# A change to a kernel

A Trainium2 kernel in Tile. Each change is traced through the code before it is run; then its result is given, and at the end why.

## The inputs

From the reference program:

~~~python
D_MODEL = 2048
BATCH = 1
SEQ = 256
DEPTH = 2
N_A_LAYERS = DEPTH // 2
N_B_LAYERS = DEPTH - N_A_LAYERS
SSM_WIDTH = D_MODEL // 2
SSM_GROUP = 16
SSM_GROUPS = SSM_WIDTH // SSM_GROUP
SSM_STATE = 64
DT_MIN = 0.001
DT_MAX = 0.1
N_HEADS = 16
HEAD_DIM = 128
N_KV_HEADS = 4
HEADS_PER_KV = N_HEADS // N_KV_HEADS
ATTN_WIDTH = N_HEADS * HEAD_DIM
KV_WIDTH = N_KV_HEADS * HEAD_DIM
N_BRANCH = 3
CMP_BLOCK = 32
CMP_STRIDE = 16
SEL_BLOCK = 64
N_SELECT = 16
WINDOW = 512
Q_BLOCK = 64
B_IN_WIDTH = ATTN_WIDTH * (1 + N_BRANCH) + N_BRANCH * N_HEADS
LN_EPS = 1e-5
DEEPNORM_ALPHA = (2 * DEPTH) ** 0.25
DEEPNORM_BETA = (8 * DEPTH) ** -0.25
MASK_VALUE = -1e30
FORCE_SCORE = 1e6
N_RET_HEADS = D_MODEL // (2 * HEAD_DIM)
N_NA_HEADS = D_MODEL // (2 * HEAD_DIM)
N_DIFF_HEADS = D_MODEL // (2 * HEAD_DIM)
N_X_HEADS = 4
X_HEAD_DIM = 128
N_MEM = 256
GRID_W = 64
NA_WIN_ROWS = 8
NA_WIN_COLS = 16
RET_CHUNK = 128
ATTN_BLOCK = 128
FFN_HIDDEN = -((-8 * D_MODEL) // (3 * 256)) * 256
def setup_inputs(seed=0):
    out = dict(first_inputs(seed))
    for name, value in second_inputs(seed + 1).items():
        if name != "x":
            out[name + "_2"] = value
    return out
def setup_inputs(seed=0):
    import zlib
    import numpy as np
    out = dict(_drawn_inputs(seed))
    spreads = {}
    factors = {'a_lam_re': 64.0,
     'a_lam_im': 48.056,
     'a_log_dt': 50.376,
     'a_b_re': 64.0,
     'a_b_im': 64.0,
     'a_c_re': 64.0,
     'a_c_im': 64.0,
     'a_b_glu': 8.0,
     'cmp_pos_k': 8.0,
     'cmp_pos_v': 8.0,
     'norm_xattn_g_2': 8.0,
     'norm_mem_g_2': 8.0,
     'norm_ffn_g_2': 2.766,
     'ret_out_g_2': 5.851,
     'na_q_g_2': 8.0,
     'na_k_g_2': 8.0,
     'na_rpb_2': 3.428,
     'diff_q_g_2': 7.781,
     'diff_k_g_2': 5.177,
     'lambda_k2_2': 3.317,
     'diff_out_g_2': 5.717,
     'xq_g_2': 8.0,
     'xk_g_2': 8.0}
    for name, (base, spread) in spreads.items():
        noise = np.random.default_rng([zlib.crc32(name.encode()), seed]).standard_normal(out[name].shape)
        drawn = base * np.exp(spread * noise) if base else spread * noise
        out[name] = jnp.asarray(drawn.astype(out[name].dtype))
    for name, factor in factors.items():
        out[name] = (out[name] * factor).astype(out[name].dtype)
    return out
~~~

## The kernel

This version passes the check below. Parts that the changes do not touch are left out, as marked.

~~~python
import math
from collections import deque
from contextlib import ExitStack
import numpy as np
import concourse.bass as bass
import concourse.tile as tile
from concourse import mybir
F32 = mybir.dt.float32
F32R = mybir.dt.float32r
AF = mybir.ActivationFunctionType
ALU = mybir.AluOpType
AX = mybir.AxisListType
NEG = -1e30
BIG = 3.0e38
SCALE = 128 ** -0.5
ALPHA = 4 ** 0.25
LN_EPS = 1e-5
RMS_EPS = 1e-6
LAM_INIT = 0.8 - 0.6 * math.exp(-0.3 * 1)
HID = 5632
GAINS = ["mix0", "mix1", "xat0", "xat1",
         "mem0", "mem1", "ffn0", "ffn1"]
HGAINS = ["na_q", "na_k", "xq0", "xq1", "xk0", "xk1", "dq", "dk", "ret", "do0", "do1"]
N_SLOT = 20
N_HALF = 19
F_FROM, F_MAX = 3, 6
DENSE_FROM = 300.0
class Ev:
    __slots__ = ("on", "t")
    def __init__(self):
        self.on = False
        self.t = 0.0
    def set(self, t):
        self.on = True
        self.t = t
class Slot:
    __slots__ = ("i", "t")
    def __init__(self, i, t):
        self.i = i
        self.t = t
class Arena:
    def __init__(self, pool, prefix, n):
        self.pool, self.prefix = pool, prefix
        self.free = deque(range(n))
        self.count = 0
    def get(self, shape, dtype=F32):
        i = self.free.popleft()
        self.count += 1
        t = self.pool.tile(shape, dtype, name=f"{self.prefix}{i}_{self.count}",
                           tag=f"{self.prefix}{i}", bufs=1)
        return Slot(i, t)
    def put(self, s):
        s.t = None
        self.free.append(s.i)
class Task:
    __slots__ = ("gen", "wake")
    def __init__(self, gen, wake):
        self.gen, self.wake = gen, wake
class Block:
    def __init__(self, src, kc, kpc=4, kph=2, ncols=512, done=None, start=None, gain=None,
                 order=None):
        self.order = order or list(range(kc))
        self.src, self.kc, self.kpc, self.kph, self.ncols = src, kc, kpc, kph, ncols
        self.done, self.start, self.gain = done, start, gain
        self.kt = kc * kpc
        self.narrow = 2 * ncols <= 128
class Lhs:
    def __init__(self):
        self.hi, self.lo = [None, None], [None, None]
        self.slots = [[], []]
        self.kev = [[Ev() for _ in range(8)] for _ in range(2)]
        self.rstd = [None, None]
        self.rev = [Ev(), Ev()]
        self.users = 0
        self.left = [0, 0]
    def set(self, t, k, n, e):
        for i in range(k // 2, (k + n) // 2):
            self.kev[t][i].set(e)
    def at(self, t, k, n):
        evs = self.kev[t][k // 2:(k + n) // 2]
        return max(e.t for e in evs) if all(e.on for e in evs) else None
class Stage:
    def __init__(self, lhs, blocks, lag=4, wcap=10, rawcap=3, held=99, head=0, busy=3.0):
        self.lhs, self.blocks, self.lag, self.wcap, self.rawcap, self.held = lhs, blocks, lag, wcap, rawcap, held
        self.head, self.busy = head, busy
        lhs.users += 1
class Half:
    __slots__ = ("stage", "blk", "first", "last", "chunk", "part", "k0", "slot", "free", "ready", "stage_end")
class Builder:
    def __init__(self, ctx, tc, d, out):
# ... lines 91 to 93 left out
        self.cp = ctx.enter_context(tc.tile_pool(name="const", bufs=1))
        self.stp = ctx.enter_context(tc.tile_pool(name="stat", bufs=1))
        self.slots = Arena(ctx.enter_context(tc.tile_pool(name="slots", bufs=1)), "s", N_SLOT)
        self.halves = Arena(ctx.enter_context(tc.tile_pool(name="halves", bufs=1)), "h", N_HALF)
        self.accp = ctx.enter_context(tc.tile_pool(name="acc", bufs=3, space=bass.MemoryType.PSUM))
        self.banks = Arena(ctx.enter_context(
            tc.tile_pool(name="side", bufs=1, space=bass.MemoryType.PSUM)), "p", 5)
        self.drp = ctx.enter_context(tc.tile_pool(name="scr", bufs=1, space=bass.MemoryType.DRAM))
# ... lines 102 to 108 left out
        self.bubble = self.moved = 0.0
        self.cold, self.pe_hist, self.pe_win, self.pe_act = True, deque(), 0, 0.0
    @staticmethod
    def n(ap):
        r = 1
        for s in ap.shape[1:]:
            r *= s
        return r
    def A(self, out, in_, func, scale=1.0, bias=None, accum=None, after=0.0):
        kw = {}
        c = (0.19 if self.pe > DENSE_FROM else 0.1) + 0.000833 * self.n(out)
        if bias is not None:
            kw["bias"] = bias
            c += 0.09
        if accum is not None:
            kw["accum_out"] = accum
            c += 0.09
        if not isinstance(scale, float):
            c += 0.09
        self.nc.scalar.activation(out=out, in_=in_, func=func, scale=scale, **kw)
        self.act = self.last = max(self.act, after, self.pe) + c
        return self.act
    def _v(self, out, after, per=0.00104, base=0.08):
        self.dve = self.last = max(self.dve, after, self.pe) + base + self.more + per * self.n(out)
        return self.dve
    def tt(self, out, a, b, op, after=0.0):
        self.nc.vector.tensor_tensor(out=out, in0=a, in1=b, op=op)
        return self._v(out, after)
    def ts(self, out, a, s1, op0, s2=None, op1=None, after=0.0):
        if s2 is None:
            self.nc.vector.tensor_scalar(out=out, in0=a, scalar1=s1, scalar2=None, op0=op0)
        else:
            self.nc.vector.tensor_scalar(out=out, in0=a, scalar1=s1, scalar2=s2, op0=op0, op1=op1)
        return self._v(out, after)
    def stt(self, out, a, s, b, op0, op1, after=0.0):
        self.nc.vector.scalar_tensor_tensor(out=out, in0=a, scalar=s, in1=b, op0=op0, op1=op1)
        return self._v(out, after, base=0.08 + self.more)
    def cp_(self, out, a, after=0.0):
        self.nc.vector.tensor_copy(out=out, in_=a)
        return self._v(out, after)
    def red(self, out, a, op, negate=False, after=0.0):
        if negate:
            self.nc.vector.tensor_reduce(out=out, in_=a, axis=AX.X, op=op, negate=True)
        else:
            self.nc.vector.tensor_reduce(out=out, in_=a, axis=AX.X, op=op)
        return self._v(a, after)
    def rec(self, out, a, after=0.0):
        self.nc.vector.reciprocal(out=out, in_=a)
        return self._v(out, after, per=0.0083)
    def ms(self, out, v, after=0.0):
        self.nc.vector.memset(out, v)
        return self._v(out, after, per=0.0005)
    def rsqrt(self, out, a, after=0.0):
        n = self.n(out)
        self.nc.gpsimd.tensor_tensor(out=out, in0=a, in1=self.nhalf[:, 0:n], op=ALU.pow)
        self.pool = max(self.pool, after, self.pe) + 0.4 + 0.16 * n
        return self.pool
    def dma(self, out, in_, after=0.0, eng="sp"):
# ... lines 167 to 180 left out
    def mm(self, out, lhsT, rhs, start, stop, after=0.0):
        self.nc.tensor.matmul(out, lhsT=lhsT, rhs=rhs, start=start, stop=stop, skip_group_check=True)
        n, m = self.n(rhs) / 2400.0, self.n(lhsT) / 1200.0
        if rhs.dtype == F32R:
            self._pe(after, max(n, m) + (0.0134 if self.pe > DENSE_FROM else 0.0025), n)
        else:
            self._pe(after, 2 * max(2 * n, m) + 0.005, 4 * n)
    def tr(self, out, in_, after=0.0):
        self.nc.tensor.transpose(out, in_, self.ident)
        self._pe(after, 0.112, 0.107)
    def _pe(self, after, c, held):
# ... lines 192 to 201 left out
        elif t > 3.413 and sum(y - max(x, t - 3.413) for x, y in h) < 0.25 * 3.413:
            self.cold = True
            self.pe_win, self.pe_act = int(t / 3.413) , 0.0
        f = 2 if self.cold else 1
# ... lines 206 to 209 left out
    def more(self):
        return 0.07 if self.pe > DENSE_FROM else 0.0
    def calm(self, x=2.0):
        while self.dve > self.pe + x:
            yield self.dve - x
    def stat(self, n=16):
        self.nstat += 1
        return self.stp.tile([128, n], F32, name=f"st{self.nstat}", tag=f"st{n}", bufs=32)
    def slot(self, shape, dtype=F32):
        while len(self.slots.free) <= max(0, self.main_min - self.main_held):
            yield self.pe + 0.3
        return self.slots.get(shape, dtype)
    def half(self, k, shape=(128, 512)):
        while len(self.halves.free) < k:
            yield self.pe + 0.3
        return [self.halves.get(list(shape)) for _ in range(k)]
    def bank(self):
        while not self.banks.free:
            yield self.pe + 0.3
        return self.banks.get([128, 512])
    def wait(self, ev):
        if not ev.on:
            yield ev
        if ev.t > self.pe:
            yield ev.t
    def spawn(self, gen, wake=0.0):
        self.tasks.append(Task(gen, wake))
    def pump(self):
        moved, end = True, self.pe + 0.9
        while moved:
            moved = False
            for tk in list(self.tasks):
# ... lines 242 to 249 left out
                except StopIteration:
                    self.tasks.remove(tk)
                moved = True
                if self.pe > end:
                    return
    @staticmethod
    def where(g):
        r = []
        while g is not None:
            r.append(f"{g.__name__}:{g.gi_frame.f_lineno}")
            g = g.gi_yieldfrom
        return ">".join(r)
    def idle(self):
# ... lines 263 to 275 left out
        if t - self.moved > 300:
            raise RuntimeError(f"stuck at {self.pos}, {len(self.slots.free)} slots, {len(self.halves.free)} halves, "
                               f"{len(self.banks.free)} banks, {[self.where(tk.gen) for tk in self.tasks]}")
        self.pe = t
        self.pump()
# ... lines 281 to 301 left out
    def load_raw(self):
        blk, c = self.chunks[self.raw_next]
        s = self.slots.get([128, blk.kpc, blk.ncols])
        self.main_held += 1
        src = blk.src[blk.order[c]].rearrange("p (k n) -> p k n", k=blk.kpc)
# ... lines 307 to 314 left out
    def split(self):
# ... lines 316 to 319 left out
        w = s.t[:, h.part * blk.kph:(h.part + 1) * blk.kph, :]
        h.slot = self.slots.get([128, 2, blk.kph, blk.ncols], F32R)
        h.free = True
        self.main_held += 1
        if blk.gain is None:
# ... lines 325 to 337 left out
    def prefetch(self):
        st = self.hs[min(self.pos[1], len(self.hs) - 1)].stage
        while True:
            moved = False
            if (self.raw_next < len(self.chunks) and len(self.raw) < st.rawcap
                    and len(self.slots.free) > self.reserve and self.main_held < st.held):
                self.load_raw()
                moved = True
            if self.split_next < len(self.hs):
                out = self.split_next - self.pos[1]
                ahead = self.split_next - self.pos[0]
                h = self.hs[self.split_next]
                if (h.chunk in self.raw and out < st.wcap and (self.main_held < st.held or ahead < 2)
# ... lines 351 to 353 left out
                    self.split()
                    moved = True
            if not moved:
                return
    def ensure(self, i):
        while self.split_next <= i:
            h = self.hs[self.split_next]
            if h.chunk in self.raw:
                if self.slots.free:
                    self.split()
                    continue
            elif self.slots.free:
                self.load_raw()
                continue
            self.idle()
    def slot_run(self, t):
# ... lines 370 to 373 left out
        if h.first:
            self.pe = max(self.pe, self.acc_free.pop(0))
            self.nacc = getattr(self, "nacc", 0) + 1
            self.acc[t] = self.accp.tile([128, 512], F32, name=f"acc{self.nacc}", tag="acc")
# ... lines 378 to 410 left out
    def acc_done(self):
        self.acc_free.append(self.last)
# ... lines 413 to 457 left out
def row_bcast(ap, n, off=0):
    return bass.AP(tensor=ap.tensor, offset=ap.offset + off, ap=[[0, 128], [1, n]])
def g4(ap):
    return ap.rearrange("p (a b) -> p a b", a=4)
def tr_split(B, srcs, hi, lo, gain=None, bias=None, after=0.0):
# ... lines 463 to 480 left out
    else:
# ... lines 482 to 484 left out
        B.A(hi, v, AF.Copy, after=e)
        e = B.tt(lo, v, hi.bitcast(F32), ALU.subtract, after=B.act)
    B.banks.put(ps)
    return e
def lhs_alloc(B, lhs, t, kt):
    if kt > 8:
        a = yield from B.slot([128, kt, 128], F32R)
        b = yield from B.slot([128, kt, 128], F32R)
        lhs.slots[t] = [a, b]
        lhs.hi[t], lhs.lo[t] = a.t, b.t
    else:
        a = yield from B.slot([128, 2, kt, 128], F32R)
        lhs.slots[t] = [a]
        lhs.hi[t], lhs.lo[t] = a.t[:, 0], a.t[:, 1]
def split_cols(B, lhs, t, k, v, after=0.0):
    hi, lo = lhs.hi[t][:, k:k + 4], lhs.lo[t][:, k:k + 4]
    e = B.A(hi, v, AF.Copy, after=after)
    e = B.tt(lo, v, hi.bitcast(F32), ALU.subtract, after=e)
    lhs.set(t, k, 4, e)
    return e
def lhs_from(B, lhs, t, src, kt, gain=None, bias=None):
    yield from lhs_alloc(B, lhs, t, kt)
    e = 0.0
    for k in range(0, kt, 4):
        c = [src[:, (k + i) * 128:(k + i + 1) * 128] for i in range(4)]
        e = yield from tr_split(B, c, lhs.hi[t][:, k:k + 4], lhs.lo[t][:, k:k + 4],
                                None if gain is None else [gain[:, k + i:k + i + 1] for i in range(4)],
                                None if bias is None else [bias[:, k + i:k + i + 1] for i in range(4)])
        lhs.set(t, k, 4, e)
        yield B.pe
    return e
# ... lines 516 to 530 left out
def head_norm(B, acc, t, rstd, gain, dst, ev=None):
# ... lines 532 to 547 left out
def tr_plain(B, src, dst, scale=1.0):
    ps = yield from B.bank()
    for h in range(4):
        B.tr(ps.t[:, h * 128:(h + 1) * 128], src[:, h * 128:(h + 1) * 128])
    if isinstance(dst, list):
        for h in range(4):
            B.A(dst[h], ps.t[:, h * 128:(h + 1) * 128], AF.Copy, scale=scale)
    else:
        B.A(dst, g4(ps.t), AF.Copy, scale=scale)
    B.banks.put(ps)
def plain_heads(B, acc, rstd, dst, scale=1.0, ev=None):
    qs, = yield from B.half(1)
    e = B.A(qs.t, acc, AF.Copy, scale=rstd)
    B.acc_done()
    yield e
    yield from tr_plain(B, qs.t, dst, scale)
    B.halves.put(qs)
    if ev is not None:
        ev.set(B.act)
def rows_out(B, acc, dst, rstd, ev=None):
    e = B.A(dst, acc, AF.Copy, scale=rstd)
    B.acc_done()
    if ev is not None:
        ev.set(e)
    return
    yield
def probs_T(B, i, p, pT, nk):
# ... lines 575 to 583 left out
    else:
        e = B.cp_(pT[:, 0:w], bk.t[:, 0:w])
    B.banks.put(bk)
    return e
def attend(B, qT, kT, nk, masks, v, sums, cols=False, norm=None):
# ... lines 589 to 593 left out
    def scaled(i, e):
        B.rec(sums[:, 4 + 2 * i:6 + 2 * i], sums[:, 2 * i:2 * i + 2], after=e)
        for h in range(2):
            o = p[i].t[:, h * 256:h * 256 + nk]
            e = B.ts(o, o, sums[:, 4 + 2 * i + h:5 + 2 * i + h], ALU.mult)
        return e
    for i in range(2):
        bk = yield from B.bank()
        for h in range(2):
            B.mm(bk.t[:, h * 256:h * 256 + nk], qT(2 * i + h), kT(2 * i + h), True, True)
        e = 0.0
        if norm is not None:
            n, en = norm
            c = slice(2 * i, 2 * i + 2)
            B.red(st[:, c], bk.t[:, 0:2 * nk].rearrange("p (h s) -> p h s", h=2), ALU.max, negate=True)
            em = B.tt(st[:, 4 + 2 * i:6 + 2 * i], st[:, c], n[:, c], ALU.mult, after=en)
        for h in range(2):
# ... lines 611 to 615 left out
            else:
# ... lines 617 to 619 left out
                e = B.A(o, o, AF.Exp, scale=-1.0, bias=st[:, j:j + 1], accum=sums[:, j:j + 1], after=e)
        B.banks.put(bk)
        if cols and norm is not None:
            e = scaled(i, e)
# ... lines 624 to 633 left out
    ob = yield from B.bank()
    first = True
    for h in range(4):
        for k in range(kt):
# ... lines 638 to 645 left out
def s5_load(B, S):
# ... lines 647 to 650 left out
    S.cm = yield from B.slot([128, 2, 64, 16])
    S.have_cm = True
    t = 0.0
    for i, nm in enumerate(("lam_re", "lam_im", "log_dt")):
# ... lines 655 to 658 left out
        B.dma(getattr(B, nm), d[nm], eng="pool")
# ... lines 660 to 662 left out
        B.pool = max(B.pool, B.pe) + 0.7
        S.td = B.dma(S.d[i].t[0:16], d["dskip"][:, 512 * i:512 * i + 512], after=B.pool, eng="pool")
def s5_params(B, S):
# ... lines 666 to 672 left out
    B.A(mag, mag, AF.Exp, after=e)
# ... lines 674 to 689 left out
    B.A(sn, th, AF.Sin, after=e)
# ... lines 691 to 697 left out
    B.tt(ar, mag, cs, ALU.mult, after=e)
# ... lines 699 to 732 left out
    e = B.ts(ps, pi_, sgn, ALU.mult)
    yield max(e, S.tb, S.td)
    S.bb = yield from B.slot([128, 2, 64, 16])
    tmp = yield from B.slot([128, 64, 16])
# ... lines 737 to 746 left out
    S.a8 = B.cp.tile([128, 2, 64], F32, name="a8")
    S.b8 = B.cp.tile([128, 2, 64], F32, name="b8")
# ... lines 749 to 755 left out
def table(B, S, dst, tmp, g, first, c0, c1, p1, op):
    oo = slice(g, g + 4)
    s8 = [128, 4, 8, 16]
    pb = lambda a: a[:, first:first + 8, oo].rearrange("p s o -> p o s")[:, :, :, None].to_broadcast(s8)
    gb = lambda a: a[:, oo, :][:, :, None, :].to_broadcast(s8)
    B.tt(dst, pb(S.pr), gb(c0), ALU.mult)
    B.tt(tmp, pb(p1), gb(c1), ALU.mult)
    return B.tt(dst, dst, tmp, op)
def s5_unit(B, S, u, et):
# ... lines 765 to 769 left out
    while S.ic_held:
        yield B.pe + 0.2
    S.ic_held = True
    for i in range(2):
        e = B.A(ics[i][:, :, 128:144], S.cm.t[:, 0, g0 + 2 * i:g0 + 2 * i + 2, :], AF.Copy)
    bk = yield from B.bank()
    yield e
    for i in range(2):
# ... lines 778 to 780 left out
        for g in range(2):
            j = 2 * i + g
            B.mm(bk.t[:, g * 144:(g + 1) * 144], et.t[:, j * 128:(j + 1) * 128], ic[:, g, :], True, True)
        bv = bk.t[:, 0:288].rearrange("p (g n) -> p g n", g=2)
        B.A(el.t[:, i * 256:(i + 1) * 256].rearrange("p (g n) -> p g n", g=2), bv[:, :, 0:128], AF.Copy)
        o = 4 * (u % 4) + 2 * i
        e = B.tt(qv[:, o:o + 2], dv[:, 2 * i:2 * i + 2], bv[:, :, 128:144], ALU.add)
        B.banks.put(bk)
    B.halves.put(et)
    S.ic_held = False
# ... lines 791 to 800 left out
    for j in range(4):
        B.mm(bk.t[:, j * 32:(j + 1) * 32], el.t[:, j * 128:(j + 1) * 128],
             S.u.t[:, (g0 + j) * 32:(g0 + j + 1) * 32], True, True)
    B.halves.put(el)
    S.et_out -= 1
    v = bk.t[:, 0:128].rearrange("p (g k) -> p k g", g=4)
    for i in range(2):
        e = B.A(S.hh[i].t[:, :, 0, g0:g0 + 4], v[:, i * 16:(i + 1) * 16, :], AF.Copy)
    B.banks.put(bk)
    S.l_left -= 1
    if S.l_left == 0:
        S.l_ev.set(e)
def s5_main(B, S):
# ... lines 814 to 824 left out
    for x in S.ic:
        B.A(x.t[:, 0:288].rearrange("p (g n) -> p g n", g=2)[:, :, 0:128],
            B.ident[:, None, :].to_broadcast([128, 2, 128]), AF.Copy)
    for q in range(4):
        B.spawn(s5_taps(B, S, q))
# ... lines 830 to 845 left out
    for i in range(4):
        bk = yield from B.bank()
        hv = S.hh[i // 2].t[:, (i % 2) * 8:(i % 2) * 8 + 8]
        B.mm(bk.t, B.swap, hv[:, :, 0, :], True, True)
        e = B.A(hv[:, :, 1, :], bk.t.rearrange("p (k g) -> p k g", k=8), AF.Copy)
        B.banks.put(bk)
    for q in range(4):
        B.spawn(s5_direct(B, S, q))
# ... lines 854 to 885 left out
def s5_ftab(B, S, u):
    ft, tm = yield from B.half(2)
    yield from B.calm()
    v = lambda h: h.t.rearrange("p (a b c) -> p a b c", a=4, b=8)
    e = table(B, S, v(ft), v(tm), 4 * u, 1, S.cm.t[:, 0], S.cm.t[:, 1], S.pi, ALU.subtract)
    B.halves.put(tm)
    S.ft[u] = ft, e
# ... lines 893 to 897 left out
    def side_by_side(i):
        h, = yield from B.half(1)
        return h, B.A(h.t.rearrange("p (o s c) -> p o s c", o=4, s=8), mv[:, 4 * i:4 * i + 4], AF.Copy)
# ... lines 901 to 918 left out
def s5_out(B, S, u, ft, hq):
# ... lines 920 to 933 left out
    e = B.A(yy.t, bk.t, AF.Copy)
    B.banks.put(bk)
    S.y[q] = False
    yield e
# ... lines 938 to 940 left out
    for g in range(4):
        r = ((q % 2) * 4 + g) * 16
        for i in range(2):
            dst = S.gr[q // 2][i].t[r:r + 16, :].rearrange("p (t n) -> p t n", t=4)
            src = bass.AP(tensor=B.sy.tensor, offset=B.sy.offset + q * 65536 + g * 128 + i * 4 * 8192,
                          ap=[[512, 16], [8192, 4], [1, 128]])
            t = B.dma(dst, src, after=w)
# ... lines 948 to 953 left out
def s5_gelu(B, S, b):
# ... lines 955 to 978 left out
    for t in range(2):
# ... lines 980 to 983 left out
        e = B.A(S.g.t[:, t, b * 512:(b + 1) * 512], bk.t, AF.Copy)
        B.banks.put(bk)
    for h in gt:
        B.halves.put(h)
# ... lines 988 to 995 left out
        B.pool = max(B.pool, B.pe) + 2.5
# ... lines 997 to 1013 left out
def stage_s5(B):
    d = B.d
    S = State()
# ... lines 1017 to 1025 left out
    B.S = S
    x = S.x = Lhs()
    def load_x():
# ... lines 1029 to 1032 left out
        def piece(t, c):
            s, w = a[t]
            w.append(B.dma(s.t[:, c * 512:(c + 1) * 512], d["x_cols"][t, :, c * 512:(c + 1) * 512]))
# ... lines 1036 to 1041 left out
        B.dma(S.bm.t, d["bmat"])
        S.tb = B.dma(S.cm.t, d["cmat"])
        for t in range(2):
            B.spawn(x_lhs(t, *a[t]))
    def x_lhs(t, s, w):
        yield from lhs_alloc(B, x, t, 16)
        for c in range(4):
            yield w[c]
            split_cols(B, x, t, 4 * c, g4(s.t[:, c * 512:(c + 1) * 512]), w[c])
        B.slots.put(s)
    def u_done(b):
        def f(t, acc):
# ... lines 1054 to 1058 left out
            for c in range(4):
                B.mm(bk.t[:, c * 128:(c + 1) * 128], h.t[:, c * 128:(c + 1) * 128], B.perm, True, True)
            B.halves.put(h)
            if t == 0:
# ... lines 1063 to 1066 left out
            for i in range(2):
                dst = S.ut[b][i].t.rearrange("p (s c t k) -> p t c s k", s=4, c=4, t=2)[:, t]
                e = B.A(dst, src[:, :, 4 * i:4 * i + 4, :], AF.Copy)
            B.banks.put(bk)
            S.half_done[b] += 1
            if S.half_done[b] == 2:
                yield e
                for i in range(2):
                    dst = bass.AP(tensor=B.su.tensor, offset=B.su.offset + i * 4 * 32768 + b * 128,
                                  ap=[[256, 128], [32768, 4], [1, 128]])
                    w = B.dma(dst, S.ut[b][i].t.rearrange("p (s n) -> p s n", s=4), after=e)
# ... lines 1078 to 1081 left out
                for s in range(8):
                    src = bass.AP(tensor=B.su.tensor, offset=B.su.offset + s * 32768 + b * 128,
                                  ap=[[256, 16], [4096, 8], [1, 128]])
                    dst = S.u.t[s * 16:(s + 1) * 16, b * 1024:(b + 1) * 1024]
# ... lines 1086 to 1088 left out
    def z_done(b):
        def f(t, acc):
            yield from B.wait(S.z_ev)
            B.A(S.zs.t[:, t, b * 512:(b + 1) * 512], acc, AF.Silu)
            B.acc_done()
        return f
# ... lines 1095 to 1129 left out
def ln_stage(B, lhs_in, weights, kc, xin, layer, nxt, after_rows=None):
    st = [[None], [None]]
    R = State()
    def rows():
        h = yield from B.half(8)
        R.g, R.b = h[:4], h[4:]
        for i in range(4):
            for j, x in enumerate((R.g, R.b)):
                B.dma(x[i].t, row_bcast(B.d["lnrow"], 512, (2 * layer + j) * 2048 + i * 512))
    old = {}
    def fetch(b):
        for t in range(2):
            h, = yield from B.half(1)
            old[t, b] = h, B.dma(h.t, xin(t)[:, b * 512:(b + 1) * 512])
    def start(b):
        def f():
            B.spawn(fetch(b))
            if b == 1:
                B.spawn(rows())
        return f
    def done(b):
        def f(t, acc):
# ... lines 1152 to 1159 left out
            X = B.X[t].t
# ... lines 1161 to 1189 left out
    B.stages.append(Stage(lhs_in, [Block(weights[i], kc, done=done(i), start=start(i)) for i in range(4)], lag=10, rawcap=3, wcap=12, busy=3.0))
def stage_nsa(B, x1, yo):
    d = B.d
    N = State()
    B.N = N
# ... lines 1195 to 1199 left out
    def start_kv():
        def g():
            N.c = yield from B.slot([128, 2, 4, 256])
            N.kk = yield from B.slot([128, 2, 4, 256])
            N.vv = yield from B.slot([128, 2, 2, 512])
            N.vbd = yield from B.slot([128, 4, 512])
            B.nc.gpsimd.memset(N.vbd.t, 0.0)
            N.ev.set(B.pe)
            for i, kind in enumerate("kv"):
                yield from compress(i, kind)
        B.spawn(g())
# ... lines 1211 to 1215 left out
    def compress(i, kind):
# ... lines 1217 to 1245 left out
        e = B.A(gv[:, :, 0:15], bk.t[:, 0:60].rearrange("p (h n) -> p h n", h=4), AF.Gelu_apprx_tanh,
                after=B.dve)
        B.banks.put(bk)
        yield max(e, t2)
        bk = yield from B.bank()
        if kind == "k":
            B.mm(bk.t[:, 0:128], w2.t[:, 0:128], gh.t[:, 0:128], True, True)
            e = B.A(B.kcm, g4(bk.t[:, 0:128]), AF.Copy)
            N.kc_ev.set(e)
        else:
# ... lines 1256 to 1260 left out
            for h in range(4):
                B.mm(bk.t[:, h * 128:(h + 1) * 128], rep.t[:, h * 128:(h + 1) * 128], w2.t[:, 0:128], True, True)
            for r in range(4):
                p = slice(r * 32, r * 32 + 32)
                e = B.A(N.vbd.t[p, :, r * 128:(r + 1) * 128], g4(bk.t)[p], AF.Copy)
            N.vc_ev.set(e)
            B.halves.put(rep)
        B.banks.put(bk)
        B.halves.put(w2)
        B.halves.put(gh)
# ... lines 1271 to 1273 left out
    def kvc_done(i):
        def f(t, acc):
            yield from B.wait(N.ev)
            yield from plain_heads(B, acc, 1.0, N.c.t[:, i, :, t * 128:(t + 1) * 128], ev=N.cev[i][t])
        return f
    def k_done(i):
        def f(t, acc):
            yield from B.wait(N.ev)
            yield from plain_heads(B, acc, 1.0, N.kk.t[:, i, :, t * 128:(t + 1) * 128], ev=N.kev[i][t])
        return f
    def v_done(i):
        def f(t, acc):
            yield from rows_out(B, acc, N.vv.t[:, i, t, :], 1.0, ev=N.vev[i][t])
        return f
    def gate_done(t, acc):
        g = B.cp.tile([128, 48], F32, name=f"gate{t}")
        e = B.cp_(g, acc[:, 48:96])
        e = B.tt(g, g, acc[:, 0:48], ALU.add, after=e)
        B.acc_done()
        e = B.A(g, g, AF.Tanh, scale=0.5, after=e)
        e = B.ts(g, g, 0.25, ALU.mult, 0.25, ALU.add, after=e)
        N.gate[t] = g
        N.gev[t].set(e)
        return
        yield
    Q = {}
    def q_done(hb):
        def f(t, acc):
            qs = Q.setdefault(hb, State())
            if t == 0:
                qs.ev, qs.t, qs.have = [Ev(), Ev()], None, Ev()
                qs.s = yield from B.slot([128, 2, 4, 128])
                qs.have.set(0)
                qs.left = 6
            else:
                yield from B.wait(qs.have)
            yield from plain_heads(B, acc, 1.0, qs.s.t[:, t], scale=SCALE, ev=qs.ev[t])
        return f
    O = {}
    def unit(hb, br, t):
# ... lines 1314 to 1324 left out
        if br == 0:
# ... lines 1326 to 1329 left out
            for h in range(4):
                B.mm(bk.t[:, h * 32:(h + 1) * 32], qT(h), B.kcm[:, hb, :], True, True)
            sv = g4(s.t[:, 0:128])
            mb = lambda m: m[:, t, :][:, None, :].to_broadcast([128, 4, 32])
            st = B.stat()
            B.tt(sv, g4(bk.t[:, 0:128]), mb(B.cadd), ALU.add)
            B.banks.put(bk)
            B.red(st[:, 0:4], sv, ALU.max)
            e = B.tt(sv, sv, st[:, 0:4][:, :, None].to_broadcast([128, 4, 32]), ALU.subtract)
# ... lines 1339 to 1345 left out
            e = B.A(eT.t[:, 0:128], bk.t[:, 0:128], AF.Copy)
            B.banks.put(bk)
            yield e
            ob = yield from B.bank()
            B.mm(ob.t, eT.t[:, 0:128], N.vbd.t[:, hb, :], True, True)
            B.halves.put(s)
            B.halves.put(eT)
# ... lines 1353 to 1367 left out
        e = B.tt(g4(o.t), g4(ob.t), sums[:, 8:12][:, :, None].to_broadcast([128, 4, 128]), ALU.mult)
        B.banks.put(ob)
        ev.o = o
        ev.ev.set(e)
    Y = {}
# ... lines 1373 to 1404 left out
    def z_start(hb, br):
        def f():
            for t in range(2):
                B.spawn(unit(hb, br, t))
        return f
# ... lines 1410 to 1419 left out
    B.stages.append(Stage(x1, blocks, lag=4, head=8, rawcap=2, wcap=10, busy=3.0))
def square_parts(B, X, c, part, after):
    tmp, = yield from B.half(1)
    e = B.A(tmp.t, X[:, c], AF.Square, accum=part, after=after)
    B.halves.put(tmp)
    return e
def residual_stage(B, lhs_in, weights, kc, nxt, gain, final=False, last=True, lag=4, order=None):
    parts = [None, None]
    def done(b):
        def f(t, acc):
            X = B.X[t].t
# ... lines 1431 to 1453 left out
    B.stages.append(Stage(lhs_in, [Block(weights[i], kc, done=done(i), order=order) for i in range(4)], lag=lag, rawcap=3, wcap=10, busy=3.0))
def stage_mix0(B, h, yo):
    d = B.d
    M = State()
    G = {}
    def y_alloc(t):
        if yo.hi[t] is None:
            yo.hi[t] = False
            yield from lhs_alloc(B, yo, t, 16)
        while not yo.hi[t]:
            yield B.pe + 0.5
    def y_cols(t, k, src, gain=None):
        yield from y_alloc(t)
        e = yield from tr_split(B, [src[:, i * 128:(i + 1) * 128] for i in range(4)],
                                yo.hi[t][:, k:k + 4], yo.lo[t][:, k:k + 4], gain)
        yo.set(t, k, 4, e)
# ... lines 1470 to 1475 left out
            def alloc():
                g.kv = yield from B.slot([128, 2048])
                if name[0] == "na":
                    g.qh = yield from B.half(2)
                    g.q = [g4(x.t) for x in g.qh]
                else:
                    g.qs = yield from B.slot([128, 2, 4, 128])
                    g.q = [g.qs.t[:, t] for t in range(2)]
                g.k = g.kv.t[:, 0:1024].rearrange("p (h s) -> p h s", h=4)
                g.v = g.kv.t[:, 1024:2048].rearrange("p (t n) -> p t n", t=2)
                g.have.set(0)
            B.spawn(alloc())
        return G[name]
    def release(g):
        g.left -= 1
        if g.left == 0:
            B.slots.put(g.kv)
            if hasattr(g, "qs"):
                B.slots.put(g.qs)
# ... lines 1495 to 1509 left out
    def na_unit(a, t):
# ... lines 1511 to 1522 left out
        ob = yield from attend(B, lambda j: g.q[t][:, j, :], lambda j: g.k[:, j, :], 256,
                               lambda j: mk[j // 2].t[:, (j % 2) * 256:(j % 2) * 256 + 256],
                               lambda j, k: g.v[:, k, j * 128:(j + 1) * 128], sums, cols=True)
        release(g)
        B.halves.put(g.qh[t])
# ... lines 1528 to 1530 left out
        split_cols(B, yo, t, 8 + 4 * a, g4(ob.t))
        B.banks.put(ob)
    R = {}
    def decay(a):
# ... lines 1535 to 1556 left out
        def f(t, acc):
            yield from B.wait(h.rev[t])
            g = group(("ret", a))
            yield from B.wait(g.have)
            if kind == "v":
                yield from rows_out(B, acc, g.v[:, t], h.rstd[t], ev=g.ev["v"][t])
                if t == 1:
                    B.spawn(ret_unit(a))
            else:
                dst = g.q[t] if kind == "q" else g.k[:, :, t * 128:(t + 1) * 128]
                yield from plain_heads(B, acc, h.rstd[t], dst, 1.0 if kind == "q" else SCALE,
                                       ev=g.ev[kind][t])
        return f
    def ret_unit(a):
# ... lines 1571 to 1576 left out
        for j in range(4):
            bk = yield from B.bank()
            for s in range(2):
                B.mm(bk.t[:, s * 256:(s + 1) * 256].rearrange("p (t q) -> p t q", t=2),
                     g.k[:, j, s * 128:(s + 1) * 128], g.qs.t[:, :, j, :], True, True)
            e = B.tt(sc[j].t, bk.t, r.dt.t[:, j, :], ALU.mult)
            B.banks.put(bk)
            yield B.pe
        yield e
        B.slots.put(r.dt)
        for t in range(2):
# ... lines 1588 to 1600 left out
            e = B.tt(g4(o.t), g4(ob.t), st[:, 8:12][:, :, None].to_broadcast([128, 4, 128]), ALU.mult, after=e)
            B.banks.put(ob)
            B.halves.put(sq)
            r.ot[t] = o
# ... lines 1605 to 1641 left out
    B.stages.append(Stage(h, blocks, lag=4, head=8, rawcap=2, wcap=6, busy=1.5))
def stage_mem(B, lhs, layer):
    d = B.d
    K = B.mem[layer]
# ... lines 1646 to 1694 left out
def stage_x(B, h, nxt, gain, layer):
    d = B.d
    oo = Lhs()
    K = State()
    def load():
        K.s = yield from B.slot([128, 2048])
        K.k = K.s.t[:, 0:1024].rearrange("p (h s) -> p h s", h=4)
        K.v = K.s.t[:, 1024:2048].rearrange("p (t n) -> p t n", t=2)
        B.dma(K.k, B.mk[layer])
        w = B.dma(K.v, B.mv[layer])
        K.ev.set(w)
# ... lines 1706 to 1708 left out
    def done(t, acc):
# ... lines 1710 to 1729 left out
        ob = yield from attend(B, lambda j: q[:, j, :], lambda j: K.k[:, j, :], 256, None,
                               lambda j, k: K.v[:, k, j * 128:(j + 1) * 128], sums, cols=True,
                               norm=(st[:, 8:12], e))
        B.halves.put(K.q[t])
# ... lines 1734 to 1737 left out
        split_cols(B, oo, t, 0, g4(ob.t))
        B.banks.put(ob)
    B.stages.append(Stage(h, [Block(d["w_xq"][layer], 4, done=done, start=lambda: B.spawn(load()),
                                  gain=B.gain(f"xat{layer}"))], lag=8, rawcap=3, wcap=10, busy=3.0))
    residual_stage(B, oo, d["w_xo"][layer], 1, nxt, gain, lag=8)
def stage_ffn(B, h, nxt, gain, layer, final=False):
# ... lines 1744 to 1770 left out
        last = gi == len(groups) - 1
        residual_stage(B, ho, ws, kc, nxt, gain, final=final, last=last)
def stage_diff(B, h, yo):
    d = B.d
    P = {}
    def hp(i):
        if i not in P:
            p = P[i] = State()
            p.kev, p.vev, p.have = [Ev(), Ev()], [Ev(), Ev()], Ev()
            p.left = 2
            def alloc():
                p.s = yield from B.slot([128, 2048])
                p.k = p.s.t[:, 0:1024].rearrange("p (h s) -> p h s", h=4)
                p.v = p.s.t[:, 1024:2048].rearrange("p (t n) -> p t n", t=2)
                p.have.set(0)
            B.spawn(alloc())
        return P[i]
    def k_done(i):
        def f(t, acc):
            yield from B.wait(h.rev[t])
            p = hp(i)
            yield from B.wait(p.have)
            yield from head_norm(B, acc, t, h.rstd[t], B.hgain("dk"), p.k[:, :, t * 128:(t + 1) * 128],
                                 ev=p.kev[t])
        return f
    def v_done(i):
        def f(t, acc):
            yield from B.wait(h.rev[t])
            p = hp(i)
            yield from B.wait(p.have)
            yield from rows_out(B, acc, p.v[:, t], h.rstd[t], ev=p.vev[t])
        return f
    def q_done(i):
        def f(t, acc):
            yield from B.wait(h.rev[t])
            p = hp(i)
            qh, = yield from B.half(1)
            q = g4(qh.t)
            qe = Ev()
            buf = yield from B.half(3)
            al, pr = buf[0], buf[1:]
            w = B.dma(al.t.rearrange("p (h s) -> p h s", h=2), d["alibi"][t, :, 2 * i:2 * i + 2, :], eng="pool")
            yield from head_norm(B, acc, t, h.rstd[t], B.hg2[:, 3:4], q, ev=qe)
            for u in range(2):
                yield from B.wait(p.kev[u])
                yield from B.wait(p.vev[u])
            yield from B.wait(qe)
            st, sums = B.stat(), B.stat()
            for a in range(2):
                bk = yield from B.bank()
                for c in range(2):
                    B.mm(bk.t[:, c * 256:(c + 1) * 256], q[:, 2 * a + c, :], p.k[:, 2 * a + c, :], True, True)
                for c in range(2):
                    j = 2 * a + c
                    o = pr[a].t[:, c * 256:(c + 1) * 256]
                    B.nc.vector.tensor_tensor_reduce(out=o, in0=bk.t[:, c * 256:(c + 1) * 256],
                                                     in1=al.t[:, a * 256:(a + 1) * 256], scale=-1.0,
                                                     scalar=BIG, op0=ALU.add, op1=ALU.min,
                                                     accum_out=st[:, j:j + 1])
                    e = B._v(o, w)
                    e = B.A(o, o, AF.Exp, scale=-1.0, bias=st[:, j:j + 1], accum=sums[:, j:j + 1], after=e)
                B.banks.put(bk)
                yield B.pe
            B.halves.put(qh)
            r = sums[:, 4:8]
            B.rec(r, sums[:, 0:4], after=e)
            B.ts(sums[:, 8:12], r, B.nlam, ALU.mult)
            for a in range(2):
                p0, p1 = pr[a].t[:, 0:256], pr[a].t[:, 256:512]
                B.ts(p1, p1, sums[:, 9 + 2 * a:10 + 2 * a], ALU.mult)
                e = B.stt(p0, p0, sums[:, 4 + 2 * a:5 + 2 * a], p1, ALU.mult, ALU.add)
            yield e
            bk = yield from B.bank()
            for a in range(2):
                for k in range(2):
                    x = (a * 2 + k) * 128
                    B.tr(bk.t[:, x:x + 128], pr[a].t[:, k * 128:(k + 1) * 128])
            e = B.A(al.t, bk.t, AF.Copy)
            B.banks.put(bk)
            yield e
            ob = yield from B.bank()
            for a in range(2):
                for k in range(2):
                    x = (a * 2 + k) * 128
                    B.mm(ob.t[:, a * 256:(a + 1) * 256], al.t[:, x:x + 128],
                         p.v[:, k, a * 256:(a + 1) * 256], a + k == 0, a + k == 2)
            B.halves.put(al)
            p.left -= 1
            if p.left == 0:
                B.slots.put(p.s)
            s2 = B.stat()
            for a in range(2):
                e = B.A(pr[0].t[:, a * 256:(a + 1) * 256], ob.t[:, a * 256:(a + 1) * 256], AF.Square,
                        accum=s2[:, a:a + 1])
            e = B.ts(s2[:, 2:4], s2[:, 0:2], 1.0 / 256, ALU.mult, RMS_EPS, ALU.add, after=e)
            e = B.rsqrt(s2[:, 4:6], s2[:, 2:4], after=e)
            for a in range(2):
                e = B.ts(pr[1].t[:, a * 256:(a + 1) * 256], ob.t[:, a * 256:(a + 1) * 256],
                         s2[:, 4 + a:5 + a], ALU.mult, after=e)
            B.banks.put(ob)
            B.halves.put(pr[0])
            yield e
            if yo.hi[t] is None:
                yo.hi[t] = False
                yield from lhs_alloc(B, yo, t, 16)
            while not yo.hi[t]:
                yield B.pe + 0.5
            e = yield from tr_split(B, [pr[1].t[:, x * 128:(x + 1) * 128] for x in range(4)],
                                    yo.hi[t][:, 4 * i:4 * i + 4], yo.lo[t][:, 4 * i:4 * i + 4],
                                    [B.hg2[:, 4 + x % 2:5 + x % 2] for x in range(4)])
            B.halves.put(pr[1])
            yo.set(t, 4 * i, 4, e)
        return f
    w = d["w_in_c"]
    blocks = []
    for i in range(4):
        blocks += [Block(w[4 + i], 4, done=k_done(i)), Block(w[8 + i], 4, done=v_done(i)),
                   Block(w[i], 4, done=q_done(i))]
    B.stages.append(Stage(h, blocks, lag=6, head=0, rawcap=2, wcap=10, busy=1.5))
def setup(B):
    d, cp = B.d, B.cp
    B.ident = cp.tile([128, 128], F32, name="ident")
    B.dma(B.ident, d["ident"])
    B.nhalf = cp.tile([128, 16], F32, name="nhalf")
    B.nc.vector.memset(B.nhalf, -0.5)
    kp = cp.tile([128, 64], F32, name="kp")
    cnt = [0]
    def keep():
        cnt[0] += 1
        return kp[:, cnt[0] - 1:cnt[0]]
    B.keep = keep
    B.perm = cp.tile([128, 128], F32, name="perm")
    B.swap = cp.tile([128, 128], F32, name="swap")
    B.sgn = cp.tile([128, 2], F32, name="sgn")
    B.causal = cp.tile([128, 256], F32, name="causal")
    B.cadd = cp.tile([128, 2, 32], F32, name="cadd")
    B.cmul = cp.tile([128, 2, 32], F32, name="cmul")
    gt = cp.tile([128, len(GAINS), 16], F32, name="gt")
    B.gain = lambda nm: gt[:, GAINS.index(nm), :]
    ht = cp.tile([128, len(HGAINS)], F32, name="ht")
    def rest():
        yield 9.0
        for nm in ("swap", "causal", "cadd", "cmul"):
            B.dma(getattr(B, nm), d[nm], eng="pool")
        B.dma(gt, d["gains"], eng="pool")
        B.dma(ht, d["hgains"], eng="pool")
    B.rest = rest
    B.hgain = lambda nm: ht[:, HGAINS.index(nm):HGAINS.index(nm) + 1]
    B.kcm = cp.tile([128, 4, 32], F32, name="kcm")
    B.lnst = [[cp.tile([128, 4, 6], F32, name=f"ln{i}{t}") for t in range(2)] for i in range(2)]
    B.hg2 = cp.tile([128, 6], F32, name="hg2")
    B.lgam = cp.tile([128, 2, 8], F32, name="lgam")
    B.nlam = cp.tile([128, 1], F32, name="nlam")
    B.su = B.drp.tile([128, 2048], F32, name="su")
    B.sy = B.drp.tile([4, 128, 512], F32, name="sy")
    B.mk = [B.drp.tile([128, 4, 256], F32, name=f"mk{i}") for i in range(2)]
    B.mv = [B.drp.tile([128, 2, 512], F32, name=f"mv{i}") for i in range(2)]
    B.xs = [B.drp.tile([128, 2048], F32, name=f"xs{t}") for t in range(2)]
    B.X = [None, None]
    B.mem = [State(), State()]
def small_consts(B):
    d = B.d
    yield 450.0
    for i, nm in enumerate(("na_q", "xq0", "xq1", "dq")):
        B.ts(B.hg2[:, i:i + 1], B.hgain(nm), SCALE, ALU.mult)
    for i in range(2):
        B.ts(B.hg2[:, 4 + i:5 + i], B.hgain(f"do{i}"), 1.0 - LAM_INIT, ALU.mult)
    c = B.cp.tile([128, 6, 16], F32, name="dec")
    w = B.dma(c[:, 0, :], row_bcast(d["decay"], 16), eng="pool")
    yield w
    x, a, z, z2, s, lg = [c[:, i, :] for i in range(6)]
    B.stt(a, x, -1.0, x, ALU.mult, ALU.min)
    e = B.A(a, a, AF.Exp, after=B.dve)
    B.ts(z, a, 2.0, ALU.add, after=e)
    B.rec(z, z)
    B.tt(z, z, a, ALU.mult)
    B.tt(z2, z, z, ALU.mult)
    B.ms(s, 2.0 / 19)
    for k in range(17, -1, -2):
        B.tt(s, s, z2, ALU.mult)
        B.ts(s, s, 2.0 / k, ALU.add)
    B.tt(s, s, z, ALU.mult)
    B.ts(x, x, 0.0, ALU.min)
    B.tt(B.lgam.rearrange("p a b -> p (a b)"), x, s, ALU.subtract)
    l, = yield from B.half(1)
    w = B.dma(l.t, row_bcast(d["lambdas"], 512), eng="pool")
    yield w
    st = B.stat()
    for i in range(2):
        B.tt(l.t[:, i * 256:i * 256 + 128], l.t[:, i * 256:i * 256 + 128],
             l.t[:, i * 256 + 128:i * 256 + 256], ALU.mult)
        e = B.red(st[:, i:i + 1], l.t[:, i * 256:i * 256 + 128], ALU.add)
    e = B.A(st[:, 2:4], st[:, 0:2], AF.Exp, after=e)
    B.tt(st[:, 4:5], st[:, 3:4], st[:, 2:3], ALU.subtract, after=e)
    B.ts(B.nlam, st[:, 4:5], LAM_INIT, ALU.subtract)
    B.halves.put(l)
def program(ctx, tc, d, out):
    B = Builder(ctx, tc, d, out)
    setup(B)
    S = stage_s5(B)
    B.spawn(B.rest())
    B.spawn(small_consts(B))
    ml = Lhs()
    for t in range(2):
        def gen(t=t):
            while B.pos[t] < 28:
                yield B.pe + 0.5
            yield from mem_lhs(B, ml, t)
        B.spawn(gen())
    B.stages.append(Stage(S.x, S.zblk, lag=2, wcap=8, rawcap=2, held=8, busy=3.0))
    B.stages.append(Stage(ml, stage_mem(B, ml, 0) + stage_mem(B, ml, 1), lag=4, wcap=8, rawcap=2, held=10, busy=1.5))
    stage_glu(B, S)
    x1 = Lhs()
    def spill(t, e):
        B.dma(B.xs[t], B.X[t].t, after=e)
        B.slots.put(B.X[t])
        B.X[t] = None
        return
        yield
    ln_stage(B, S.yo, d["a_w_out"], 2, lambda t: d["x"][t * 128:(t + 1) * 128, :], 0, x1, after_rows=spill)
    yo = Lhs()
    stage_nsa(B, x1, yo)
    h0 = Lhs()
    def rows2(t, e):
        st = B.stat()
        for b in range(4):
            e = yield from square_parts(B, B.X[t].t, slice(b * 512, b * 512 + 512), st[:, b:b + 1], e)
        e = rms_from(B, h0, t, st[:, 0:4], 2048, e)
    ln_stage(B, yo, d["b_w_out"], 4, lambda t: B.xs[t], 1, h0, after_rows=rows2)
    y0 = Lhs()
    stage_mix0(B, h0, y0)
    hx = Lhs()
    residual_stage(B, y0, d["w_out_ab"], 4, hx, None, order=[2, 3, 0, 1])
    hf = Lhs()
    stage_x(B, hx, hf, B.gain("ffn0"), 0)
    h1 = Lhs()
    stage_ffn(B, hf, h1, B.gain("mix1"), 0)
    y1 = Lhs()
    stage_diff(B, h1, y1)
    hx = Lhs()
    residual_stage(B, y1, d["w_out_c"], 4, hx, None)
    hf = Lhs()
    stage_x(B, hx, hf, B.gain("ffn1"), 1)
    stage_ffn(B, hf, None, None, 1, final=True)
    B.run()
def tiles(w, nb=512):
    K, n = w.shape
    return np.ascontiguousarray(w.reshape(K // 512, 4, 128, n // nb, nb).transpose(3, 0, 2, 1, 4)).reshape(
        n // nb, K // 512, 128, 4 * nb)
def layout(i):
    a = {}
    f = np.float32
    ix = np.arange(128)
    a["x"] = i["x"][0]
    a["mem"] = i["mem_2"][0]
    cols = lambda v: v.reshape(2, 128, 16, 128).transpose(0, 3, 2, 1).reshape(2, 128, 2048)
    a["x_cols"], a["mem_cols"] = cols(i["x"][0]), cols(i["mem_2"][0])
    order = np.array([(b * 4 + c) * 8 + g for b in range(2) for g in range(8) for c in range(4)])
    lr, li = i["a_lam_re"][0][order].T, i["a_lam_im"][0][order].T
    a["lam_re"] = np.concatenate([lr, lr], 0)
    a["lam_im"] = np.concatenate([li, li], 0)
    a["log_dt"] = i["a_log_dt"][0][order]
    br, bi = i["a_b_re"][0][order].transpose(1, 0, 2), i["a_b_im"][0][order].transpose(1, 0, 2)
    a["bmat"] = np.stack([np.concatenate([br, bi], 0), np.concatenate([bi, br], 0)], 1)
    cr, ci = i["a_c_re"][0][order].transpose(2, 0, 1), i["a_c_im"][0][order].transpose(2, 0, 1)
    a["cmat"] = np.stack([np.concatenate([cr, ci], 0), np.concatenate([ci, cr], 0)], 1)
    a["dskip"] = np.zeros((16, 64, 16), f)
    a["dskip"][np.arange(16), :, np.arange(16)] = i["a_d"][0].reshape(64, 16)[order].T
    a["dskip"] = a["dskip"].reshape(16, 1024)
    a["b_glu"] = i["a_b_glu"][0]
    a["lnrow"] = np.stack([i["ln_g"][0], i["ln_b"][0], i["ln_g"][1], i["ln_b"][1]]).reshape(-1)
    for k in "kv":
        a["pos_" + k] = i["cmp_pos_" + k].T
        a["w1_" + k] = i["cmp_w1_" + k].reshape(2, 16, 128, 128).transpose(0, 2, 1, 3)
        a["w2_" + k] = i["cmp_w2_" + k]
    a["a_w_in"] = tiles(i["a_w_in"][0])
    a["a_w_glu"] = tiles(i["a_w_glu"][0])
    a["a_w_out"] = tiles(i["a_w_out"][0])
    a["kv_w"] = tiles(i["kv_w"])
    a["b_w_in"] = tiles(i["b_w_in"][0][:, :8192])
    a["b_gate"] = i["b_w_in"][0][:, 8192:].reshape(1, 1, 16, 128, 48).transpose(0, 1, 3, 2, 4).reshape(1, 1, 128, 768)
    a["b_w_out"] = tiles(i["b_w_out"][0])
    a["w_in_ab"] = tiles(i["w_in_ab_2"][0])
    a["w_out_ab"] = tiles(i["w_out_ab_2"][0])
    a["w_in_c"] = tiles(i["w_in_c_2"][0])
    a["w_out_c"] = tiles(i["w_out_c_2"][0])
    a["w_xq"] = np.stack([tiles(w)[0] for w in i["w_xq_2"]])
    a["w_xkv"] = np.stack([tiles(w) for w in i["w_xkv_2"]])
    a["w_xo"] = np.stack([tiles(w) for w in i["w_xo_2"]])
    a["w_ffn_in"] = np.stack([
        np.ascontiguousarray(w.reshape(4, 4, 128, 2, 22, 256).transpose(4, 0, 2, 1, 3, 5)).reshape(22, 4, 128, 2048)
        for w in i["w_ffn_in_2"]])
    a["w_ffn_out"] = np.stack([tiles(w) for w in i["w_ffn_out_2"]])
    col = lambda v: v.reshape(16, 128).T
    a["gains"] = np.stack([col(v) for v in (
        i["norm_mix_g_2"][0], i["norm_mix_g_2"][1],
        i["norm_xattn_g_2"][0], i["norm_xattn_g_2"][1], i["norm_mem_g_2"][0], i["norm_mem_g_2"][1],
        i["norm_ffn_g_2"][0], i["norm_ffn_g_2"][1])], 1)
    a["hgains"] = np.stack([i["na_q_g_2"][0], i["na_k_g_2"][0], i["xq_g_2"][0], i["xq_g_2"][1],
                            i["xk_g_2"][0], i["xk_g_2"][1], i["diff_q_g_2"][0], i["diff_k_g_2"][0],
                            i["ret_out_g_2"][0], i["diff_out_g_2"][0][:128], i["diff_out_g_2"][0][128:]], 1)
    a["decay"] = np.concatenate([i["ret_decay_fwd_2"][0], i["ret_decay_bwd_2"][0]])
    a["lambdas"] = np.concatenate([i["lambda_q1_2"][0], i["lambda_k1_2"][0], i["lambda_q2_2"][0], i["lambda_k2_2"][0]])
    a["ident"] = np.eye(128, dtype=f)
    perm = np.zeros((128, 128), f)
    k, s = ix // 8, ix % 8
    perm[ix, (7 - s) * 16 + k] = 1.0
    a["perm"] = perm
    a["swap"] = np.roll(np.eye(128, dtype=f), 64, axis=0)
    sg = np.where(ix < 64, -1.0, 1.0).astype(f)
    a["sgn"] = np.stack([sg, -sg], 1)
    q = ix[:, None]
    a["causal"] = np.concatenate([np.zeros((128, 128), f), np.where(ix[None, :] <= q, 0.0, NEG).astype(f)], 1)
    t = ix[:, None, None] + 128 * np.arange(2)[None, :, None]
    n = np.arange(32)[None, None, :]
    ok = (16 * n + 31 <= t) & (n < 15)
    a["cadd"] = np.where(ok, 0.0, NEG).astype(f)
    a["cmul"] = np.where(ok, 1.0, 0.0).astype(f)
    tt = np.arange(256)[None, None, :]
    ss = ix[:, None, None] + 128 * np.arange(2)[None, :, None]
    a["rel"] = np.stack([np.maximum(tt - ss, 0), np.maximum(ss - tt, 0)]).astype(f).reshape(2, 128, 512)
    slopes = 2.0 ** (-8.0 * np.arange(1, 9) / 8)
    qq = np.arange(256).reshape(2, 128)[:, :, None, None]
    a["alibi"] = (-slopes[None, None, :, None] * np.abs(qq - np.arange(256)[None, None, None, :])).astype(f)
    p = np.arange(256)
    r, c = p // 64, p % 64
    cs = np.clip(c - 8, 0, 48)
    inside = (c[None, :] >= cs[:, None]) & (c[None, :] < cs[:, None] + 16)
    dr = r[None, :] - r[:, None] + 7
    dc = np.clip(c[None, :] - c[:, None] + 15, 0, 30)
    idx = np.where(inside, dr * 31 + dc, 15 * 31)
    rpb = np.concatenate([i["na_rpb_2"][0].reshape(8, 465), np.full((8, 1), NEG, f)], 1)
    a["na_bias"] = rpb[:, idx].reshape(8, 2, 128, 256).transpose(1, 2, 0, 3)
    return {"in_" + k: np.ascontiguousarray(v) for k, v in a.items()}
def kernel(**inputs):
    import concourse.bacc as bacc
    from concourse.bass_utils import run_bass_kernel_spmd as run
    arrays = layout({k: np.asarray(v) for k, v in inputs.items()})
    nc = bacc.Bacc("TRN2", target_bir_lowering=False, num_devices=1)
    d = {k[3:]: nc.dram_tensor(k, v.shape, F32, kind="ExternalInput").ap() for k, v in arrays.items()}
    out = nc.dram_tensor("out_x", (256, 2048), F32, kind="ExternalOutput").ap()
    with tile.TileContext(nc) as tc, ExitStack() as ctx:
        program(ctx, tc, d, out)
    r = run(nc, [arrays], core_ids=[0])
    return r.results[0]["out_x"].reshape(1, 256, 2048)
~~~

## The check

Each version is built for the chip and then run in the instruction-level simulator with its race detector on. The run must end, and the outputs must be finite and agree with the reference within bounds. A version can fail by a data race, a semaphore race, a deadlock, NaN or inf, wrong values, a read of memory that it has not written, or a refusal by the build. The simulator fills memory that was never written with NaN and refuses most reads of bytes that still belong to an earlier tile. Tile gives a tile its slot at its first write; tiles of one tag take their slots in the order in which the code first writes them, while other ready work may be reordered; a deadlock over slots is found when the kernel is built.

## Change 1, to the kernel above

~~~diff
--- before.py
+++ after.py
@@ -1968,6 +1968,13 @@
     B = Builder(ctx, tc, d, out)
     setup(B)
     S = stage_s5(B)
+    tb = B.banks.get([128, 512])
+    for j in range(4):
+        B.nc.tensor.matmul(tb.t[32*j:32*j+32, 0:128], lhsT=B.ident[:, 32*j:32*j+32], rhs=B.ident, start=True, stop=True, skip_group_check=True, tile_position=(0, 32*j))
+    tb2, = B.half_now = [B.halves.get([128,512])]
+    B.A(tb2.t, tb.t, AF.Copy)
+    B.halves.put(tb2)
+    B.banks.put(tb)
     B.spawn(B.rest())
     B.spawn(small_consts(B))
     ml = Lhs()
~~~

### Trace

1. The diff has one hunk, in `program`, after `S = stage_s5(B)` and before the first spawn printed there.
   - `tb = B.banks.get([128, 512])` takes a side PSUM bank (pool `side`, tags p0 to p4).
   - Four fp32 matmuls write `tb.t[32*j:32*j+32, 0:128]`, with `B.ident[:, 32*j:32*j+32]` stationary, `B.ident` moving and `tile_position=(0, 32*j)`.
   - `tb2` is a [128, 512] half from the `halves` arena. The same one-element list is also bound to `B.half_now`.
   - `B.A(tb2.t, tb.t, AF.Copy)` copies bank to half on ScalarE. Both are then put back.

2. Python names. `tb2, = B.half_now = [...]` evaluates the list once, unpacks it into `tb2` and stores it on the builder. `Builder` prints no `__slots__`, and no printed line reads `half_now`. `Arena.put` sets `s.t = None` only after the copy has been issued, so `tb2.t` and `tb.t` are valid at the call. Names close.

3. Arena state. `self.banks` has 5 indices and `self.halves` has 19. `stage_s5` is partly left out, but its printed work sits in generators and callbacks. If nothing was taken yet, bank 0 and half 0 are popped and then appended, leaving the bank order 1,2,3,4,0. Later users take whatever index comes first and build fresh tiles under that tag. PSUM stays at 3 `acc` plus 5 `side`, which is 8 banks, and the half reuses an existing tag, so no space is added.

4. Is `B.ident` written before the matmul reads it? `setup(B)` runs `B.dma(B.ident, d["ident"])` earlier in program order, and a tile dependency carries the wait. The body of `dma` is left out. This read is ordered.

5. Matmul operands, by trip.
   - j=0: stationary [128, 32], moving [128, 128], output partitions 0 to 31, columns 0 to 127.
   - j=1: output partitions 32 to 63, position (0, 32).
   - j=3: stationary columns 96 to 127, output partitions 96 to 127, position (0, 96).
   K is 128 and M is 32. The Trainium skill's page on TensorE says the output's start partition is the column tile, at 0/32/64/96, and that the row comes from the operand's start partition, here 0. The positions agree. Each output is 128 fp32 wide, 512 bytes, inside one bank.

6. Do four `start=True` matmuls in one bank disturb each other? The skill's PSUM page puts the cleared region at bank × written quadrants, so each j clears only its own quadrant. None of them accumulates. They share one row tile, and different column tiles may write one bank together. No collision arises among them.

7. What has been written in `tb` when the copy reads it? The union over j=0..3 is partitions 0 to 127 by columns 0 to 127. That is 512 bytes of each partition's 2048.

8. What does the copy read? `B.A(tb2.t, tb.t, AF.Copy)` passes the whole tile as `in_`, and `A` forwards it unchanged to `nc.scalar.activation`. It reads columns 0 to 511 on all partitions. Columns 128 to 511, 384 fp32 values or 1536 bytes per partition, have no writer under this tile. Could an earlier tile have filled them? That tile would be a different one of the same tag, and its bytes would not count as this tile's data. In the ordinary case the bank has had no tile before and still holds the NaN fill.

9. Comparison with a printed partial user of a bank: `s5_unit` writes `bk.t[:, 0:288]` and reads only `bv` from that range. The new copy has no such bound on its input.

10. Does the bad data travel? `tb2` is released at once and no printed line reads that tile again, so the NaN does not reach `out_x`. The failure is therefore the read itself, not an output value. The activation is still an emitted instruction and reads those bytes on every schedule.

11. Remaining places. Tile dependencies order the matmuls before the copy, and the copy before the next owner of p0 or h0. The change in `self.act` only shifts the builder's time model by about half a microsecond. Neither `get` waits, so no slot cycle forms here.

12. Weighing. The operands, column tiles, space and ordering all close. The copy of 512 columns after writes to only 128 is certain on every schedule and comes very early in the run. The forecast is a refused read of PSUM that was never written. NaN being reported on the way is the weaker alternative, and a pass would follow only if a discarded read goes unchecked.

Verdict before the run: it reads memory that it has not written, or goes out of bounds (chance of passing: 7 in 100).

### Result

The version read memory that it had not written, or went out of bounds.

~~~text
RuntimeError: Attempt to read data for psum tensor p0_1_106 (id: 1) accessed memory that's partially uninitialized
~~~

## Why change 1 failed

Another version passed the same check. Against the failing version:

~~~diff
--- before.py
+++ after.py
@@ -1972,7 +1972,7 @@
     for j in range(4):
         B.nc.tensor.matmul(tb.t[32*j:32*j+32, 0:128], lhsT=B.ident[:, 32*j:32*j+32], rhs=B.ident, start=True, stop=True, skip_group_check=True, tile_position=(0, 32*j))
     tb2, = B.half_now = [B.halves.get([128,512])]
-    B.A(tb2.t, tb.t, AF.Copy)
+    B.A(tb2.t[:, 0:128], tb.t[:, 0:128], AF.Copy)
     B.halves.put(tb2)
     B.banks.put(tb)
     B.spawn(B.rest())
~~~

The message names `p0_1_106`, the first tile taken from the side-bank arena, which is `tb`. The four matmuls write `tb.t[32*j:32*j+32, 0:128]` for j = 0 to 3. Together they fill all 128 partitions, but only columns 0 to 127 of 512. `B.A(tb2.t, tb.t, AF.Copy)` then hands the whole tile to ScalarE, so columns 128 to 511, 384 fp32 values or 1536 bytes per partition, are read with no writer. The written quarter beside the unwritten rest fits "partially uninitialized".

The rule comes from the message and the check's own statement: a read of PSUM that was never written is refused.

The repair's `B.A(tb2.t[:, 0:128], tb.t[:, 0:128], AF.Copy)` bounds the read to the written columns, which cures the fault.

On a chip the copy would most likely read whatever an earlier kernel left in the bank, since the Trainium skill's PSUM page says nothing resets the data between kernels in a process. `tb2` goes back at once through `B.halves.put(tb2)` and no line reads that tile, so the output would not change. That is not run. Only the checker objects.

The trace in hindsight. Steps 7 and 8 decided it: 128 columns written, 512 read, on tile p0 before any other tile held that bank. The name `p0_1` settles step 3's open point, that `stage_s5` had taken no bank earlier. Step 10's claim that the read itself fails, not an output value, is borne out by the message. The passing version keeps the same matmuls, so it settles for the checker what steps 5 and 6 argued about column tiles and quadrants; for a chip that rests on the skill's pages. Step 4 rested partly on the left-out body of `dma`, and step 3 on the left-out parts of `stage_s5`.

To carry over. When a change evacuates a freshly taken PSUM tile, compare the columns and partitions its matmuls write with the exact range the copy reads; a whole-tile read after a partial write is refused even if the result is thrown away.
